# A change to a kernel

A Trainium2 kernel in raw Bass. Each change is traced through the code before it is run; then its result is given, and at the end why.

## The inputs

From the reference program:

~~~python
D_MODEL = 1024
BATCH = 1
SEQ = 512
DEPTH = 1
N_META = 16
BLOCK_Q = 128
EPS = 1e-6
NEG_INF = -1e30
SSM_WIDTH = D_MODEL // 2
SSM_GROUP = 16
SSM_GROUPS = SSM_WIDTH // SSM_GROUP
SSM_STATE = 64
DT_MIN = 1e-3
DT_MAX = 1e-1
ATT_HEADS = 4
QK_DIM = 64
V_DIM = 2 * QK_DIM
ATT_WIDTH = ATT_HEADS * V_DIM
QK_COLS = ATT_HEADS * 2 * QK_DIM
IN_COLS = SSM_WIDTH + 2 * QK_COLS + ATT_WIDTH + 2 * D_MODEL
SPLITS = (SSM_WIDTH,
          SSM_WIDTH + QK_COLS,
          SSM_WIDTH + 2 * QK_COLS,
          SSM_WIDTH + 2 * QK_COLS + ATT_WIDTH,
          SSM_WIDTH + 2 * QK_COLS + ATT_WIDTH + D_MODEL)
D_FF = ((8 * D_MODEL // 3 + 127) // 128) * 128
CONV_W = 3
DEPTH_2 = 2
GLA_HEADS = 4
GLA_DK = D_MODEL // 2 // GLA_HEADS
GLA_DV = D_MODEL // GLA_HEADS
GLA_GATE_RANK = 16
GLA_TAU = 16.0
GLA_CHUNK = 64
NSA_HEADS = 16
NSA_GROUPS = 4
NSA_HPG = NSA_HEADS // NSA_GROUPS
NSA_HEAD_DIM = D_MODEL // NSA_HEADS
CMP_BLOCK = 32
CMP_STRIDE = 16
CMP_HIDDEN = 256
SLC_BLOCK = 64
def setup_inputs(seed=0):
    out = dict(first_inputs(seed))
    for name, value in second_inputs(seed + 1).items():
        if name != "x":
            out[name + "_2"] = value
    return out
def setup_inputs(seed=0):
    import zlib
    import numpy as np
    out = dict(_drawn_inputs(seed))
    spreads = {}
    factors = {'ssm_a_re': 200.0,
     'ssm_glu_b': 8.0,
     'conv_b': 3.193,
     'gla_norm_g_2': 3.464,
     'nsa_cmp_pe_2': 3.792,
     'ssm_a_im': 10.739,
     'ssm_log_dt': 2.73,
     'ssm_b_re': 11.721,
     'ssm_b_im': 19.061,
     'ssm_c_re': 11.363,
     'ssm_c_im': 14.065}
    for name, (base, spread) in spreads.items():
        noise = np.random.default_rng([zlib.crc32(name.encode()), seed]).standard_normal(out[name].shape)
        drawn = base * np.exp(spread * noise) if base else spread * noise
        out[name] = __import__('jax').numpy.asarray(drawn.astype(out[name].dtype))
    for name, factor in factors.items():
        out[name] = (out[name] * factor).astype(out[name].dtype)
    return out
~~~

## The kernel

This version passes the check below. Parts that the changes do not touch are left out, as marked.

~~~python
from contextlib import ExitStack, contextmanager
import itertools
import math
import numpy as np
import concourse.bass as bass
from concourse import mybir
F32 = mybir.dt.float32
I32 = mybir.dt.int32
U32 = mybir.dt.uint32
F32R = mybir.dt.float32r
ALU = mybir.AluOpType
ACT = mybir.ActivationFunctionType
# ... lines 13 to 189 left out
class Program:
    def __init__(self, nc, A, places1, places2, root):
        self.nc, self.A, self.p1, self.p2, self.root, self.stage_sems = nc, A, places1, places2, root, []
        self.offset = {}
        self.ps = root.enter_context(nc.psum_tensor("ps", [P, 8, 512], F32))
# ... lines 195 to 225 left out
    def sb(self, ctx, name, shape, dt=F32):
        self.offset[name] = -(-self.nc.sbuf_base // 32) * 32
        return ctx.enter_context(self.nc.sbuf_tensor(name, shape, dt))
# ... lines 229 to 297 left out
        n = x[0].shape[1]
        for k in range(n):
            for a, b in THREE:
                ins = self.nc.tensor.matmul(out, w[a][:, k, col:col + m], x[b][:, k].bitcast(F32R),
                                            start=(k == 0 and a == b), stop=(k == n - 1 and a == 1))
        return ins.then_inc(done, 1)
    def tm_product3(self, pe, S, q0, n, x, read, done, bank_free):
        for i in range(n):
            w = S.both(pe, q0 + i, slab_view(2, D))
            for kk in range(2):
                k = 2 * i + kk
                for t in range(TT):
                    if k == 0:
                        bank_free(t)
                    for a, b in THREE:
                        for hf in range(2):
                            ins = self.nc.tensor.matmul(self.ps[:, 2 * t + hf, :], x[a][:, k, P * t:P * (t + 1)].bitcast(F32R),
                                                        w[b][:, kk, hf * 512:hf * 512 + 512],
                                                        start=(k == 0 and a == b), stop=(k == 2 * n - 1 and a == 1))
                    if k == 2 * n - 1:
                        ins.then_inc(done, 1)
            if i < n - 1:
                ins.then_inc(read, 1)
    def norm_stage(self, tag, gam, bet, dstT=None, dstT_lo=None, to_dram=None):
        nc, ps, W, h, st = self.nc, self.ps, self.W, self.h, self.lst
        with self.new_stage() as ctx:
# ... lines 324 to 330 stand in the diff
                    for hf in range(2):
                        act.wait_ge(turned, 2 * t + hf + 1)
                        nc.scalar.copy(dstT[:, 4 * hf:4 * hf + 4, P * t:P * (t + 1)].bitcast(F32R), bank(t, hf)).then_inc(evac, 1)
            @block.vector
            def _(dve):
                def lo_part(t):
                    for hf in range(2):
                        q, c = slice(4 * hf, 4 * hf + 4), slice(P * t, P * (t + 1))
                        dve.wait_ge(evac, 2 * t + hf + 1)
                        nc.vector.tensor_tensor(dstT_lo[:, q, c].bitcast(F32R), bank(t, hf), dstT[:, q, c], ALU.subtract).then_inc(lo_out, 1)
                link = Chain(dve, own)
                dve.wait_ge(self.rooted, 2 * self.n_ln)
                for t in range(TT):
                    if t >= 2:
                        self.centre(dve, link, gam, t)
                    nc.vector.scalar_tensor_tensor(h[:, t, :], h[:, t, :], st[:, 2, t:t + 1], bet, ALU.mult, ALU.add).then_inc(normed, 1)
                    if dstT is not None and t:
                        lo_part(t - 1)
                if dstT is not None:
                    lo_part(TT - 1)
            @block.tensor
            def _(pe):
                for t in range(TT if dstT is not None else 0):
                    pe.wait_ge(normed, t + 1)
                    for k in range(KD):
                        ins = nc.tensor.transpose(ps[:, 2 * t + k // 4, (k % 4) * P:(k % 4) * P + P], h[:, t, k * P:(k + 1) * P], self.ident[:])
# ... lines 357 to 368 left out
        link(self.nc.vector.scalar_tensor_tensor(y, y, scale, new, ALU.mult, ALU.add, accum_out=st[:, 3, t:t + 1]))
# ... lines 370 to 389 left out
    def front_stage(self, m):
        nc, ps, W, A, h = self.nc, self.ps, self.W, self.A, self.h
        with self.new_stage() as ctx:
# ... lines 393 to 419 left out
            sq = sb(ctx, "fr_sq", [P, 2, T1])
# ... lines 421 to 426 left out
            (a_in, c_in, b_in, g_in, m_in, lam_in, zeroed, start, a_turned, sin_in, sin_out, padded, c_turned, c_out, rs, normed, turned, evac, low,
             lam_sum, lam_exp, proj_out, v_read, vt_built, vt_done, vt_out, r_built, k_done, k_out, x_done, x_out, x_read,
             s_out, y_done, y_out, sq_done, r_done, q_out, u_stored, k_stored, own, actown) = self.sems(
# ... lines 430 to 432 left out
                "r_done", "q_out", "u_stored", "k_stored", "own", "act_own")
            proj_done, y_in = m["proj_done"], m["y_in"]
            m["y_stored"], m["y_out"] = y_stored, y_out
            names = ("are", "aim", "ldt", "dt", "th", "mag", "lr", "li", "sn", "sh", "nre", "den", "rden",
                     "fre", "fim", "x", "kf", "r", "q", "p2", "t0", "t1", "at", "cs", "ec", "es")
            pv = {n: prm[:, i, :] for i, n in enumerate(names)}
            x_loads = [(self.ident[:], self.const(1, "ident"))] + [(h[:, t, :], A["x"][0, t * P:(t + 1) * P, :]) for t in range(TT)]
            x_loads += [(h[0:META, TT, :], A["meta_tokens"])]
            a_loads = [(an[:, 0], A["ssm_a_re"].rearrange("o (j g) p -> (o j) (g p)", g=2)),
                       (an[:, 1], A["ssm_a_im"].rearrange("o (j g) p -> (o j) (g p)", g=2)),
                       (ldt, A["ssm_log_dt"][0].partition_broadcast(P))]
            c_loads = [(craw[:, 0], A["ssm_c_re"].rearrange("o (t j) c p -> (o j c) t p", t=4)),
                       (craw[:, 1], A["ssm_c_im"].rearrange("o (t j) c p -> (o j c) t p", t=4)),
                       (parity, self.const(1, "parity"))]
            b_loads = [(braw[:, 0], A["ssm_b_re"].rearrange("o (j g) p c -> (o g p) j c", g=2)),
                       (braw[:, 1], A["ssm_b_im"].rearrange("o (j g) p c -> (o g p) j c", g=2)),
                       (dcol, A["ssm_d"].rearrange("o (t j) c -> (o j c) t", t=4)), (eye16, self.const(1, "eye16"))]
            lam_loads = [(lam4[:, i, :], A[n][0].partition_broadcast(P)) for i, n in enumerate(("lam_q1", "lam_k1", "lam_q2", "lam_k2"))]
            m_loads = [(mean64[:], self.const(1, "mean64"))]
            for i, n in enumerate(("q_norm_g", "k_norm_g")):
                for g in range(2):
                    m_loads.append((gc[64 * g:64 * g + 64, i:i + 1], A[n].rearrange("o d -> d o")))
            order = FRONT
            turn = {x[0:2]: i for i, x in enumerate(order)}
            moves = []
            for x in order:
                moves += [q[0:2] for q in x[2:] if q[0] in "cvk" or q[0:2] + x[0:2] in (("y", 0, "p", 11), ("y", 1, "t", 3), ("y", 2, "t", 8))]
                moves += [x[0:2]]
# ... lines 461 to 467 stand in the diff
                pe.wait_ge(a_in, 16 * len(a_loads))
                for i in range(2):
                    ins = nc.tensor.transpose(ps[:, 6, 16 * i:16 * i + 16], an[:, i], ident[0:16, 0:16])
                ins.then_inc(a_turned, 1)
                for i, (r, t, c0) in enumerate(TILES1):
                    pe.wait_ge(normed, i + 1)
                    for k in range(KD):
                        n4 = 2 * i + k // 4
                        if k % 4 == 0 and n4 >= 4:
                            pe.wait_ge(low, n4 - 3)
                        ins = nc.tensor.transpose(ps[:, n4 % 4, (k % 4) * P:(k % 4) * P + r], y[0:r, i % 2, k * P:(k + 1) * P], ident[0:r, 0:r])
                        if k % 4 == 3:
                            ins.then_inc(turned, 1)
                pe.wait_ge(low, 2 * len(TILES1))
                def piece(what, i):
                    U = uT[:, i].rearrange("p (g n) -> p g n", g=8)
                    if what == "c":
                        pe.wait_ge(padded, 1)
                        for part in range(2):
                            for t in range(4):
                                ins = nc.tensor.transpose(ps[:, 4 + part, t * P:(t + 1) * P], cpad[:, part, t].rearrange("p g c -> p (g c)"), ident[:])
                        ins.then_inc(c_turned, 1)
                        yield
                    elif what == "v":
                        pe.wait_ge(vt_built, i + 1)
# ... lines 493 to 593 left out
            def _(act):
# ... lines 595 to 618 left out
                for what, i in moves:
# ... lines 620 to 633 left out
                    elif what == "p":
# ... lines 635 to 637 left out
                        else:
                            if i >= 6:
                                act.wait_ge(q_out, i - 5)
# ... lines 641 to 683 left out
            def _(pool):
# ... lines 685 to 698 left out
                def normalise(i):
                    pool.wait_ge(r_done, i + 1)
                    nc.gpsimd.tensor_tensor(qkT[:, i], qkT[:, i], sq[:, i % 2], ALU.mult).then_inc(q_out, 1)
# ... lines 702 to 709 left out
                    pool.wait_ge(u_stored, 16 * (i + 1))
                    for s in range(C8):
                        pool.dma_start(uT[16 * s:16 * s + 16, i].rearrange("p (g n) -> p g n", g=8),
                                       self.s5_u[i].rearrange("(g c) s n -> s c g n", c=16)[C8 - 1 - s]).then_inc(u_in[i], 16)
                def taps(i):
                    pool.wait_ge(k_out, i + 1)
                    pool.dma_start(self.s5_k[i], Kp[:, i % 2, :]).then_inc(k_stored, 16)
                    pool.wait_ge(k_stored, 16 * (i + 1))
                    if i >= 2:
                        pool.wait_ge(y_done, i - 1)
                    for s in range(C8):
                        pool.dma_start(T[16 * s:16 * s + 16, i % 2], self.s5_k[i].rearrange("(g c) x -> c g x", c=16)[:, :, 16 * s:16 * s + P])\
                            .then_inc(t_in[i], 16)
                normalise(0)
                normalise(1)
                taps(0)
                normalise(2)
                normalise(3)
                taps(1)
                for i in range(4, 8):
                    normalise(i)
                y_home(0)
                y_home(1)
                taps(2)
                taps(3)
                pool.wait_ge(x_read, 4)
                pool.dma_start(m["alibi"][:], self.const(1, "alibi")).then_inc(m["alibi_in"], 16)
                y_home(2)
            @block.vector
            def _(dve):
                link = Chain(dve, own)
                V = nc.vector
                def round_of(x, scale):
                    link(V.tensor_scalar(pv["kf"], x, scale, 12582912.0, ALU.mult, ALU.add))
                    link(V.tensor_scalar(pv["kf"], pv["kf"], 12582912.0, None, ALU.subtract))
                def reduce_by(x, parts):
                    src = x
                    for c in parts:
                        link(V.scalar_tensor_tensor(pv["r"], pv["kf"], -c, src, ALU.mult, ALU.add))
                        src = pv["r"]
                def exp_of(dst, x):
                    link(V.tensor_scalar(pv["x"], x, -87.0, 88.0, ALU.max, ALU.min))
                    round_of(pv["x"], 1.4426950408889634)
                    reduce_by(pv["x"], (0.693359375, -2.12194440e-4))
                    link(V.tensor_scalar(pv["q"], pv["r"], 1 / 5040, None, ALU.mult))
                    for c in (1 / 720, 1 / 120, 1 / 24, 1 / 6, 1 / 2, 1.0):
                        link(V.scalar_tensor_tensor(pv["q"], pv["q"], c, pv["r"], ALU.add, ALU.mult))
                    link(V.tensor_scalar(pv["kf"], pv["kf"], 127.0, 8388608.0, ALU.add, ALU.mult))
                    link(V.tensor_copy(ki[:], pv["kf"]))
                    link(V.scalar_tensor_tensor(dst, pv["q"], 1.0, ki[:].bitcast(F32), ALU.add, ALU.mult))
                def mul(d, a, b):
                    link(V.tensor_tensor(d, a, b, ALU.mult))
                def product(dr, di, ar_, ai_, br_, bi_, t):
                    mul(dr, ar_, br_)
                    mul(t, ai_, bi_)
                    link(V.tensor_tensor(dr, dr, t, ALU.subtract))
# ... lines 766 to 956 left out
                for n, (to, frm) in enumerate(x_loads):
                    sp.dma_start(to, frm).then_inc(x_in[n], 16)
                for to, frm in c_loads:
                    sp.dma_start(to, frm).then_inc(c_in, 16)
                sp.dma_start(g1, A["norm1_g"][0].partition_broadcast(P)).then_inc(g_in, 16)
                W.send(sp)
    def attend_stage(self, m):
        nc, ps, W = self.nc, self.ps, self.W
        units = [(hd, i) for hd in range(H1) for i in range(TT + 1)]
        shape = [(META, META, 0)] + [(P, META + P * i, META + P * (i - 1)) for i in range(1, TT + 1)]
        KT = [(META, 0)] + [(P, META + P * t) for t in range(TT)]
        N = len(units)
        turns = N + 3
        load = [2 + sum(3 + shape[units[u][1]][1] / 100 for u in (it, it - 1) if 0 <= u < N) for it in range(turns)]
        upto = [round(32 * sum(load[0:it]) / sum(load)) for it in range(turns + 1)]
        halves = [range(upto[it], upto[it + 1]) for it in range(turns)]
        turn_of = {hh: it for it in range(turns) for hh in halves[it]}
        with self.new_stage() as ctx:
            S, gT = m["S"], m["gT"]
            s = self.sb(ctx, "da_s", [P, 3, 2, T1])
            w = self.sb(ctx, "da_w", [P, 2, T1])
            wT = self.sb(ctx, "da_wT", [P, 2, 5, P])
            st = self.sb(ctx, "da_st", [P, 3, 8])
            alibi = m["alibi"]
            m_done, s_done, s_read, maxed, exped, w_done, t_done, t_out, o_done, o_out, own = self.sems(
# ... lines 982 to 988 stand in the diff
                    if it < N:
                        hd, i = units[it]
                        nq, nk, q0 = shape[i]
                        if it:
                            pe.wait_ge(s_read, it)
                        for j in range(2):
                            q, k = (qk[64 * j:64 * j + 64, 4 * x + hd] for x in range(2))
                            ins = nc.tensor.matmul(ps[0:nq, j, 0:min(nk, 512)], q[:, q0:q0 + nq], k[:, 0:min(nk, 512)], start=True, stop=True)
                        if nk > 512:
                            for j in range(2):
                                q, k = (qk[64 * j:64 * j + 64, 4 * x + hd] for x in range(2))
                                if j:
                                    pe.wait_ge(m_done, hd + 1)
                                ins = nc.tensor.matmul(ps[0:nq, 4, META * j:META * j + nk - 512], q[:, q0:q0 + nq], k[:, 512:nk], start=True, stop=True)
                                if j == 0:
                                    ins.then_inc(m_done, 1)
                        ins.then_inc(s_done, 1)
                        yield
                    u = it - 2
                    if 0 <= u < N:
                        hd, i = units[u]
                        nq, nk, q0 = shape[i]
                        pe.wait_ge(w_done, u + 1)
                        if u:
                            pe.wait_ge(t_out, u)
# ... lines 1014 to 1137 left out
    def mix_stage(self, m):
        nc, ps, W, A, h = self.nc, self.ps, self.W, self.A, self.h
        with self.new_stage() as ctx:
# ... lines 1141 to 1157 left out
            c_, ge = (uflat[:, D * i:D * i + D].rearrange("p (a c) -> p a c", a=2) for i in range(2))
            a_sb = [m["alibi"][:, 0:2 * AW], h[:, TT, 0:2 * AW]]
            xs0, xs1 = self.over("fd_xs0", [P, 2, SEQ], "n2_g"), self.over("fd_xs1", [P, 2, 2, SEQ], "uT", (FFN_LINE - self.offset["uT"]) % LINE)
            xh0 = self.over("fd_xh0", [P, 2, SEQ], "mx_yl", 2 * T1 * 4 + (FFN_LINE - self.offset["mx_yl"] - 2 * T1 * 4) % LINE)
            xs = [(xh0[:], xs0[:]), (xs1[:, 0], xs1[:, 1])]
            xh, xl = dense(hT), dense(hlo)
            g_more = self.over("ffgT_more", [P, 8, T1], "mx_yh")
            def glu(i, n=1):
                y, i = (gT, i) if i < 16 else (g_more, i - 16)
                return y[:, i:i + n, 0:SEQ]
            (loaded2, h_added, rs, normed, turned, xt_hi, xt_lo, o_read, a_done, a_out, b_done, c_done, ge_done, g_done, f_hi, f_lo,
             xs_hi, xs_lo, dn_read, y_done, y_added, x_turned, x_hi, x_lo, o_done) = self.sems(
                "ff", "loaded", "h_added", "rs", "normed", "turned", "xt_hi", "xt_lo", "o_read", "a_done", "a_out", "b_done", "c_done",
                "ge_done", "g_done", "f_hi", "f_lo", "xs_hi", "xs_lo", "dn_read", "y_done", "y_added", "x_turned", "x_hi", "x_lo", "o_done")
            loads2 = [(g2[:], A["norm2_g"][0].partition_broadcast(P))]
            loads2 += [(cw[:, j, :], A["conv_w"][0, j].rearrange("(t p) -> p t", p=P)) for j in range(3)]
            loads2.append((cw[:, 3, :], A["conv_b"][0].rearrange("(t p) -> p t", p=P)))
            turns = mix_turns()
            NA = 2 * H1
            at = {x: c for c, x in enumerate(turns)}
            KT = [(META, 0, TT)] + [(P, META + P * t, t) for t in range(TT)]
            NK = len(KT)
            three = [m["ws"][:, 0], m["ws"][:, 1], m["spare"]]
            n_up = [n for p in self.n_up for n in p]
            NU, ND = len(n_up), len(self.n_dn)
            ff_read = [(a_done, q + 2) if q % 2 == 0 else (b_done, q + 1) for q in range(NU)] + [(dn_read, i + 1) for i in range(ND)]
# ... lines 1184 to 1190 stand in the diff
                return ps[:, y_pair[t] + hf, :].rearrange("p (k c) -> p k c", k=4)
            def pair(c):
                return ps[:, 2 * (c % 4):2 * (c % 4) + 2, 0:HALF]
            def home(i):
                return (hT[:, 4 + i], hlo[:, 4 + i]) if i < 4 else (yh[:, i - 4], yl[:, i - 4])
            @block.tensor
            def _(pe):
                def product(c, w, col, x, n):
                    for hf, (a, e) in enumerate(HALVES):
                        for k in range(n):
                            for wa, xa in THREE:
                                ins = nc.tensor.matmul(ps[:, 2 * (c % 4) + hf, 0:HALF], w[wa][:, k, col:col + P], x[xa][:, k, a:e].bitcast(F32R),
                                                       start=(k == 0 and wa == xa), stop=(k == n - 1 and wa == 1))
                    ins.then_inc(pr_done, 1)
                pe.wait_ge(loaded, 16 * len(loads))
                for c, (what, i) in enumerate(turns):
                    if 4 <= c < NA:
                        pe.wait_ge(u_out if turns[c - 4][0] == "u" else m_out, turns[c - 4][1] + 1)
                    elif NA <= c < NA + 4:
                        pe.wait_ge(u_out if turns[c - 4][0] == "u" else m_out, turns[c - 4][1] + 1)
                    elif c >= NA + 4:
                        pe.wait_ge(dve_out, c - 3 - NA)
                    if what == "m":
                        pe.wait_ge(sq_done, i + 1)
                        for hf, (a, e) in enumerate(HALVES):
                            ins = nc.tensor.matmul(ps[:, 2 * (c % 4) + hf, 0:HALF], mean128[:], sq[:, i, a:e], start=True, stop=True)
# ... lines 1217 to 1560 left out
    def gla_project(self, m):
        nc, ps, W, A, h = self.nc, self.ps, self.W, self.A, self.h
        with self.new_stage() as ctx:
# ... lines 1564 to 1574 left out
            state = kt[:, 0:2].rearrange("p a (b c) -> p (a b) c", c=256)
            gn = sb(ctx, "gl_gn", [P, 2])
            eps = sb(ctx, "gl_eps", [P, 1])
            ws = self.sb_line(ctx, "gp_ws", [P, 2, 2, 2048], 0)
            sq = kt[:, 2:4]
            loaded, start, qk_done, qk_out, low_done, low_out, z_done, z_out, e_done, cs_done, eb_done, dd_done, et_done, \
                v_read, v_done, v_out, r_done, r_out, hi_done, lo_done, e_free, own, actown, kt_done, kt_out, s_done, s_out, kv_done, st_done, \
                o_done, o_out, sq_done, sq_sum, mean_done, mean_out, rs, o_ready, oh_done, ol_done, go_read, y_done, y_out = self.sems(
                    "gp", "loaded", "start", "qk_done", "qk_out", "low_done", "low_out", "z_done", "z_out", "e_done",
                    "cs_done", "eb_done", "dd_done", "et_done", "v_read", "v_done", "v_out", "r_done", "r_out",
                    "hi_done", "lo_done", "e_free", "own", "act_own", "kt_done", "kt_out", "s_done", "s_out", "kv_done", "st_done",
                    "o_done", "o_out", "sq_done", "sq_sum", "mean_done", "mean_out", "rs", "o_ready", "oh_done", "ol_done", "go_read", "y_done", "y_out")
            loads = [(wup, A["gla_w_gate_up_2"][0]), (bg[:], A["gla_b_gate_2"].rearrange("o (t p) -> p (o t)", p=P)),
                     (restart, self.const(2, "restart")), (mask, self.const(2, "glamask")),
                     (gn[:], A["gla_norm_g_2"].rearrange("o (a p) -> p (o a)", p=P))]
            homes, free_by = Split.in_turn(ws, 17, [(low_done, 1)] + [(qk_done, 2 * i + 2) for i in range(4)] + [(v_read, i + 1) for i in range(3)]
                                           + [(v_done, TT)] + [(r_done, 2 * i + 2) for i in range(4)] + [(go_read, i + 1) for i in range(3)])
            S = Split(W, nc, homes, self.n_glow + self.n_gqk + self.n_gv + self.n_gr + self.n_go, [KD * 16] + [2048] * 16, hi_done, lo_done,
                      free_by)
            bank = (5, 6, 7, 0, 1, 2, 3, 4)
            units = [(hd, p) for hd in range(GH) for p in range(4)]
            N = len(units)
            turns = range(-2, N + 3)
            passes = {it: range(192 * n // len(turns), 192 * (n + 1) // len(turns)) for n, it in enumerate(turns)}
            tiles_of = {it: [j for j in range(8) if it in passes and 24 * j + 23 in passes[it]] for it in range(-2, N + 6)}
            ybank = (0, 4, 6, 2)
# ... lines 1601 to 1607 stand in the diff
                return (it - 6) // 4 if 6 <= it <= N + 2 and (it - 6) % 4 == 0 else None
            @block.tensor
            def _(pe):
                self.fm_product3(S.both(pe, 0, slab_view(KD, 16)), 0, x, ps[0:16, 0, :], low_done, m=16)
                pe.wait_ge(low_out, 1)
                pe.wait_ge(loaded, 16 * len(loads))
                for hd in range(GH):
                    nc.tensor.matmul(ps[:, 1 + hd, :], wup[:, hd * P:(hd + 1) * P], glow, start=True, stop=True).then_inc(z_done, 1)
                for i in range(8):
                    w = S.both(pe, 1 + i // 2, slab_view(KD, 256))
                    if i >= 4:
                        pe.wait_ge(z_out, i - 3)
                    self.fm_product3(w, (i % 2) * P, x, ps[:, bank[i], :], qk_done)
                self.tm_product3(pe, S, 5, 4, x, v_read, v_done, lambda t: pe.wait_ge(qk_out, (5, 7, 8, 8)[t]))
                def groups(it):
                    if it < 0:
                        pe.wait_ge(e_free, 1)
                        pe.wait_ge(v_out, it + 4)
                        for hd in (2 * it + 4, 2 * it + 5):
                            for t in range(TT):
                                ins = nc.tensor.transpose(ps[:, 2 + hd, P * t:P * t + P], kt[:, hd, t * P:(t + 1) * P], self.ident[:])
                            ins.then_inc(kt_done, 1)
                        yield
                    if 0 <= it < N:
                        hd, p = units[it]
                        if it == 0:
# ... lines 1634 to 1908 left out
    def moe_stage(self, tag, units, next_held, xT, yb, first, ln_loads):
        nc, ps, W, A, h = self.nc, self.ps, self.W, self.A, self.h
        with self.new_stage() as ctx:
# ... lines 1912 to 1944 left out
            rh, rl = (ws[:, 3 + y].rearrange("p a (t c) -> p (a t) c", t=2) for y in range(2))
            normed, turned, evac, rs, rh_done, rl_done, hot, xp_done, xp_out, gate_done, gw_done, aown = self.sems(
                tag, "normed", "turned", "evac", "rs", "rh_done", "rl_done", "hot", "xp_done", "xp_out", "gate_done", "gw_done", "aown")
            ln_in, squared, lst, n_ln = self.ln_in, self.squared, self.lst, self.n_ln
            self.n_ln += 1
            hot_done, hot_out, yh_out, yl_out, back_done, centred = self.sems(
                tag, "hot_done", "hot_out", "yh_out", "yl_out", "back_done", "centred")
            LAST = NB - 2
            hot_flat = onehot[:].rearrange("p t c -> p (t c)")
            yh, yl = ([xbT[:, (LAST + n) % 2, a].rearrange("p k c -> p (k c)") for n in range(2)] for a in range(2))
            turned_hot = [hot_flat[:, SEQ:2 * SEQ], hot_flat[:, 0:SEQ]]
            def returned(t):
                return (ps[:, 0:2], ps[:, 5:7], ps[:, 3:5], ps[:, 2:8:5])[t]
            n_sent = 16 * 2 * TT
            (loaded, zeroed, ones_set, rows_in, lg_done, s_out, g_done, cum_done, gid_done, slot_done, sent, xt_done, xt_hi, xt_lo,
             hi_done, lo_done, slab_read, sg_out, h_done, t_done, t_hi, t_lo, d_done, y_out, y_in, h_out, own) = self.sems(
                tag, "loaded", "zeroed", "ones_set", "rows_in", "lg_done", "s_out", "g_done", "cum_done", "gid_done", "slot_done",
                "sent", "xt_done", "xt_hi", "xt_lo", "hi_done", "lo_done", "slab_read", "sg_out", "h_done", "t_done",
                "t_hi", "t_lo", "d_done", "y_out", "y_in", "h_out", "own")
            x_in, y_stored = self.sems(tag + "_x_in", 0, 1), self.sems(tag + "_y_stored", 0, 1)
            loads = [(wr[:, :, 0:NE], A["moe_w_router_2"].rearrange("(k p) e -> p k e", p=P)),
                     (br[:], A["moe_b_router_2"].partition_broadcast(P)),
                     (mc[:], A["const2"][:, c0:c1])]
            xbank = (0, 1, 2, 3, 6, 7, 2, 3)
            NU = len(units)
            slabs = sorted(n for u in units for n in u)
# ... lines 1971 to 1977 stand in the diff
            def _(pe):
                for t in range(TT + 2):
                    if t < TT:
                        pe.wait_ge(normed, t + 1)
                        for k in range(KD):
                            b = 2 * (t % 2) + k // 4
                            if t >= 2 and k % 4 == 0:
                                pe.wait_ge(evac, 2 * (t - 2) + k // 4 + 1)
                            ins = nc.tensor.transpose(ps[:, b, P * (k % 4):P * (k % 4) + P], h[:, t, k * P:(k + 1) * P], self.ident[:])
                            if k % 4 == 3:
                                ins.then_inc(turned, 1)
                    if t == 1:
                        pe.wait_ge(loaded, 16 * len(loads))
                        pe.wait_ge(ones_set, 3)
                    u = t - 1
                    if 0 <= u < TT:
                        pe.wait_ge(evac, 2 * u + 2)
                        if u >= 2:
                            pe.wait_ge(part_out, u - 1)
                        for k in range(KD):
                            g = 32 * (k % 4)
                            ins = nc.tensor.matmul(ps[g:g + 32, 6 + u % 2, 0:P], wr[:, k, :], xT[:, k, P * u:P * (u + 1)],
                                                   start=(k < 4), stop=(k >= 4))
                        ins.then_inc(part_done, 1)
                    u = t - 2
                    if u >= 0:
# ... lines 2004 to 2481 left out
    def nsa_project(self, m):
        nc, ps, W, A, h = self.nc, self.ps, self.W, self.A, self.h
        with self.new_stage() as ctx:
            sb = self.sb
            x, kd = (m["xh"], m["xl"]), m["kd"]
            raw, t2 = (m["gb"][:, i].rearrange("p (a c) -> p a c", a=2) for i in range(2))
            cos, sin = h[:, TT, 0:SEQ], h[:, TT, SEQ:2 * SEQ]
            swap = sb(ctx, "np_swap", [P, P])
            pe_ = sb(ctx, "np_pe", [P, 32])
            kc = m["o"][:].rearrange("p (a b) (c d n) -> p a b c d n", a=2, c=2, d=2)
            ws = self.sb_line(ctx, "np_ws", [P, 2, 2, 2048], 0)
            by_feature = m["vsw"][0:48, TT - 1, :]
            loaded, pr_done, raw_out, sw_done, rope_done, kc_out, dup, paired, own, cosd, g_done, g_out, g_turned, v_done, v_out, hi_done, lo_done = \
                self.sems("np", "loaded", "pr_done", "raw_out", "sw_done", "rope_done", "kc_out", "dup", "paired", "own", "cos_done",
                          "g_done", "g_out", "g_turned", "v_done", "v_out", "hi_done", "lo_done")
            normed, turned, x_hi, x_lo = self.sems("np", "normed", "turned", "x_hi", "x_lo")
            loads = [(cos, self.const(2, "cos")), (sin, self.const(2, "sin")), (swap[:], self.const(2, "swap"))]
            loads += [(pe_[64 * g:64 * g + 64, :], A["nsa_cmp_pe_2"].rearrange("o t d -> d (o t)")) for g in range(2)]
            rope = [(self.n_nq[i // 2], i % 2, ("q", i)) for i in range(8)]
            flat = [(self.n_nkv[j], i, (j, i)) for j in range(2) for i in range(2)]
            rope2 = [(self.n_nkv[2 + j], i, ("k", j, i)) for j in range(2) for i in range(2)]
            tiles = [("flat", *x) for x in flat] + [("rope", *x) for x in rope2] + [("rope", *x) for x in rope]
            NT = len(tiles)
            nrope = [sum(t[0] == "rope" for t in tiles[:i]) for i in range(NT + 1)]
            q_place, k_place = (self.over("np_" + n, [P, 2, 2048], n)[:] for n in ("nqT", "nkd"))
            homes = [ws[:, 0], ws[:, 1], q_place, k_place, ws[:, 0], ws[:, 1], q_place] + [ws[:, i % 2] for i in range(4)]
            free_by = [None, None, None, None, (v_done, TT), (v_done, TT), (g_done, 1)] + [(pr_done, n) for n in (4, 6, 10, 12)]
# ... lines 2509 to 2515 stand in the diff
            def _(pe):
                def turn_tile(t):
                    pe.wait_ge(normed, t + 1)
                    if t >= 2:
                        pe.wait_ge(x_lo, 2 * (t - 1))
                    for k in range(KD):
                        ins = nc.tensor.transpose(turned_bank(t, k // 4)[:, k % 4, :], h[:, t, k * P:(k + 1) * P], self.ident[:])
                        if k % 4 == 3:
                            ins.then_inc(turned, 1)
                def values(t):
                    pe.wait_ge(x_lo, 2 * t + 2)
                    for j in range(2):
                        w = S.both(pe, j, slab_view(KD, 256))
                        for k in range(KD):
                            for a, b in THREE:
                                ins = nc.tensor.matmul(ps[:, t, 256 * j:256 * j + 256], x[a][:, k, P * t:P * (t + 1)].bitcast(F32R),
                                                       w[b][:, k, :], start=(k == 0 and a == b), stop=(k == KD - 1 and a == 1))
                    ins.then_inc(v_done, 1)
                turn_tile(0)
                turn_tile(1)
                values(0)
                turn_tile(2)
                values(1)
                turn_tile(3)
                values(2)
# ... lines 2541 to 2697 left out
                sp.wait_ge(dup, 16 * 8)
                sp.wait_ge(paired, 16 * 32)
    def nsa_compress(self, m):
        nc, ps, W, A = self.nc, self.ps, self.W, self.A
        with self.new_stage() as ctx:
            sb = self.sb
            C4 = NG * NCMP
            hs = sb(ctx, "cm_hs", [P, 2, 256])
            h1 = sb(ctx, "cm_h1", [P, 2, C4])
            h1v = sb(ctx, "cm_h1v", [P, 2, NG, 4, 32])
            w2k = sb(ctx, "cm_w2k", [P, 2, P])
            w2v = sb(ctx, "cm_w2v", [P, 2, 64])
            raw = sb(ctx, "cm_raw", [P, C4])
            t1 = sb(ctx, "cm_t1", [P, NG, NCMP])
            cs = sb(ctx, "cm_cs", [P, 2 * NCMP])
            swap = sb(ctx, "cm_swap", [P, P])
            loaded, h_done, h_out, turned, h1_out, rep_done, k_done, k_out, sw_done, v_done, v_out, zeroed, own = self.sems(
                "cm", "loaded", "h_done", "h_out", "turned", "h1_out", "rep_done", "k_done", "k_out", "sw_done", "v_done", "v_out",
                "zeroed", "own")
            causal = sb(ctx, "cm_causal", [P, P])
            anyb = sb(ctx, "cm_any", [P, TT])
            t_loaded = self.sem("cm_t_loaded")
            tables = [(causal[:], self.const(2, "causal")), (m["cmask"][:], self.const(2, "cmpmask").rearrange("p (t n) -> p t n", t=TT)),
                      (anyb[:], self.const(2, "cmpany"))]
            w2 = A["nsa_w_cmp_k2_2"][0].rearrange("(k p) d -> p k d", p=P)
            loads = [(w2k[:, :, 0:64], w2), (w2k[:, :, 64:128], w2),
# ... lines 2724 to 2730 stand in the diff
                    n = self.n_cmp[kv][q]
                    W.arrived(pe, n)
                    w = slab_view(8, 256)(W.slot(n))
                    for k in range(8):
                        ins = nc.tensor.matmul(ps[:, kv, 0:256], m["kpair"][kv][q][:, P * k + q:P * k + q + P], w[:, k, :],
                                               start=(q == 0 and k == 0), stop=(q == 1 and k == 7))
                    if q == 0:
                        W.retire(n, ins)
                    else:
                        ins.then_inc(h_done, 1)
                        W.retired_by(n, h_done, kv + 1)
                def turn(kv):
                    pe.wait_ge(h_out, kv + 1)
                    for k in range(2):
                        ins = nc.tensor.transpose(ps[:, 2 + kv, P * k:P * (k + 1)], hs[:, kv, P * k:P * (k + 1)], self.ident[:])
                    ins.then_inc(turned, 1)
                hidden(0, 0)
                hidden(0, 1)
                hidden(1, 0)
                turn(0)
                hidden(1, 1)
                pe.wait_ge(loaded, 16 * len(loads))
                pe.wait_ge(h1_out, 1)
                for k in range(2):
                    ins = nc.tensor.matmul(ps[:, 4, 0:C4], w2k[:, k, :], h1[:, k], start=(k == 0), stop=(k == 1))
                ins.then_inc(k_done, 1)
# ... lines 2757 to 2818 left out
            @block.sync
            def _(sp):
                W.send(sp)
    def nsa_attention(self, m):
        nc, ps, W = self.nc, self.ps, self.W
        with self.new_stage() as ctx:
            sb = self.sb
            qT, kd, vsw, gates, vc, pcT, kcT = m["qT"], m["kd"], m["vsw"], m["gates"], m["vc"], m["pcT"], m["kcT"]
            pc = [x.rearrange("p (h n) -> p h n", n=32) for y in (m["xT"][:, 6:8].rearrange("p a c -> p (a c)"), self.h[:, TT, :])
                  for x in (y[:, 0:512], y[:, 512:1024])]
            cst = sb(ctx, "na_cst", [P, TT, 3, NH])
            p = m["xT"][:, 0:6].rearrange("p (s e) c -> p s e c", e=2)
            pT = m["gb"][:].rearrange("p s (e c) -> p s e c", e=2)
            oh, ol = (sb(ctx, "na_" + n, [P, KD, SEQ]) for n in ("oh", "ol"))
            ws = sb(ctx, "na_ws", [P, 2, 2, 2048])
            st = sb(ctx, "na_st", [P, 4, 8])
            cb, ib, cmask = m["cb"], m["ib"], m["cmask"]
            s_done, maxed, exped, scaled, t_done, t_out, pv_done, o_done, hi_out, lo_out, \
                hi_done, lo_done, w_read, y_done, centred, own = self.sems(
                    "na", "s_done", "maxed", "exped", "scaled", "t_done", "t_out",
                    "pv_done", "o_done", "hi_out", "lo_out", "hi_done", "lo_done", "w_read", "y_done", "centred", "own")
            c_zeroed, c_read, c_shifted, c_exped, c_scaled = self.sems("nc", "zeroed", "read", "shifted", "exped", "scaled")
            CT = (2, 3, 6, 7)
            product_of = {16 if u == 0 else 8 * u + 12: u for u in range(NH // 2)}
            units = [(u, j, i) for u in range(NH // 2) for j in range(2) for i in (3, 2, 1, 0)]
            N, PAIR = len(units), 8
# ... lines 2845 to 2851 stand in the diff
                        pe.wait_ge(exped, 2 * N)
                        pe.wait_ge(lo_out, KD - 1)
                    elif t == 2:
                        pe.wait_ge(t_out, 2 * N)
                    elif t == 3:
                        pe.wait_ge(lo_out, KD)
                return free
            @block.tensor
            def _(pe):
                for it in range(N + 5):
                    if it < N:
                        u, j, i = units[it]
                        nk = P * (i + 1)
                        if it >= 2:
                            pe.wait_ge(exped, 2 * (it - 1))
                            if it - 2 in CT:
                                pe.wait_ge(c_read, CT.index(it - 2) + 1)
                        for e in range(2):
                            r = slice(64 * e, 64 * e + 64)
                            nc.tensor.matmul(ps[:, 2 * (it % 2) + e, 0:nk], qT[r, u, P * i:P * (i + 1)],
                                             kd[r, j, u // 2, 0:nk], start=True, stop=False)
                        for e in range(2):
                            ins = nc.tensor.matmul(ps[:, 2 * (it % 2) + e, P * i:nk], ib[:], cb[:], start=False, stop=True)
                        if it in CT:
                            c = CT.index(it)
                            for v in range(NH // 2):
# ... lines 2878 to 3029 left out
        self.ctx, self.x = ctx, x
    def close(self):
        self.ctx.close()
def build(nc, A, out, places1, places2):
    with ExitStack() as root:
        root.enter_context(nc.allow_non_contiguous_dma(reason="small parameters"))
        K = Program(nc, A, places1, places2, root)
        ctx = root.enter_context(ExitStack())
        ctx.enter_context(nc.sbuf_tensor("xT_gap", [P, 224 // 4], F32, side="right"))
        held = Held(ctx, *(ctx.enter_context(nc.sbuf_tensor(n, [P, KD, T1], F32, side="right")) for n in ("xT_hi", "xT_lo")))
# ... lines 3040 to 3059 left out
~~~

## The check

Each version is built for the chip and then run in the instruction-level simulator with its race detector on. The run must end, and the outputs must be finite and agree with the reference within bounds. A version can fail by a data race, a semaphore race, a deadlock, NaN or inf, wrong values, a read of memory that it has not written, or a refusal by the build. The simulator fills memory that was never written with NaN and refuses most reads of bytes that still belong to an earlier tile.

## Change 1, to the kernel above

~~~diff
--- before.py
+++ after.py
@@ -324,7 +324,7 @@
             normed, turned, evac, lo_out, own = self.sems(tag, "normed", "turned", "evac", "lo_out", "own")
             def bank(t, hf):
                 return ps[:, 2 * t + hf, :].rearrange("p (k c) -> p k c", k=4)
-            block = ctx.enter_context(nc.Block())
+            block = ctx.enter_context(nc.Block(no_gpsimd_drain=True))
             @block.scalar
             def _(act):
                 for t in range(TT if dstT is not None else 0):
@@ -461,7 +461,7 @@
                 moves += {("p", 6): [("x", 0)], ("m", 3): [("x", 1)], ("t", 1): [("x", 2)], ("t", 6): [("x", 3)]}.get(x[0:2], [])
             moves += [("y", 3)]
             KT = [(META, 0)] + [(P, META + P * t) for t in range(TT)]
-            block = ctx.enter_context(nc.Block())
+            block = ctx.enter_context(nc.Block(no_gpsimd_drain=True))
             @block.tensor
             def _(pe):
                 pe.wait_ge(x_in[0], 16)
@@ -982,7 +982,7 @@
                 "da", "m_done", "s_done", "s_read", "maxed", "exped", "w_done", "t_done", "t_out", "o_done", "o_out", "own")
             gate_done, gate_out = m["gate_done"], m["gate_out"]
             qk, v, oT, hT, hlo = m["qkT"], m["v"], m["oT"], m["hT"], m["hlo"]
-            block = ctx.enter_context(nc.Block())
+            block = ctx.enter_context(nc.Block(no_gpsimd_drain=True))
             @block.tensor
             def _(pe):
                 def attention(it):
@@ -1184,7 +1184,7 @@
             F = Split(W, nc, [three[q % 3] for q in range(NU + ND)], n_up + self.n_dn, [2048] * (NU + ND), f_hi, f_lo,
                       [(pr_done, at["a", 7] + 1), (o_read, 1), (o_read, 2)] + ff_read[0:NU + ND - 3])
             y_pair = (4, 2, 0, 6)
-            block = ctx.enter_context(nc.Block())
+            block = ctx.enter_context(nc.Block(no_gpsimd_drain=True))
             def turn_bank(x, hf, n=P):
                 return ps[:, 4 + 2 * (x % 2) + hf, :].rearrange("p (k c) -> p k c", k=4)[:, :, 0:n]
             def out_bank(t, hf):
@@ -1601,7 +1601,7 @@
             centred, zeroed = self.sems("gl", "centred", "zeroed")
             self.zeros_in = self.sem("zeros_in")
             self.n_ln += 1
-            block = ctx.enter_context(nc.Block())
+            block = ctx.enter_context(nc.Block(no_gpsimd_drain=True))
             def rows(n):
                 return slice(64 * (n % 2), 64 * (n % 2) + 64)
             def head_of(it):
@@ -1971,7 +1971,7 @@
             at = {n: q for q, n in enumerate(slabs)}
             NQ = len(slabs)
             down = [n in {u[2] for u in units} for n in slabs]
-            block = ctx.enter_context(nc.Block())
+            block = ctx.enter_context(nc.Block(no_gpsimd_drain=True))
             def part(q, y):
                 return ws[:, q % SPLITS, y].bitcast(F32R)
             @block.tensor
@@ -2509,7 +2509,7 @@
             S = Split(W, nc, homes, self.n_nv + [self.n_gate] + self.n_nkv + self.n_nq, [2048] * 2 + [KD * 48] + [2048] * 8,
                       hi_done, lo_done, free_by)
             FIRST = 3
-            block = ctx.enter_context(nc.Block())
+            block = ctx.enter_context(nc.Block(no_gpsimd_drain=True))
             def turned_bank(t, hf):
                 return ps[:, 4 + 2 * (t % 2) + hf, :].rearrange("p (k c) -> p k c", k=4)
             @block.tensor
@@ -2724,7 +2724,7 @@
                      (w2v[:], A["nsa_w_cmp_v2_2"][0].rearrange("(k p) d -> p k d", p=P)),
                      (cs[:, 0:NCMP], self.const(2, "coscmp")), (cs[:, NCMP:2 * NCMP], self.const(2, "sincmp")),
                      (swap[:], self.const(2, "swap"))]
-            block = ctx.enter_context(nc.Block())
+            block = ctx.enter_context(nc.Block(no_gpsimd_drain=True))
             @block.tensor
             def _(pe):
                 def hidden(kv, q):
@@ -2845,7 +2845,7 @@
             homes, free_by = Split.in_turn(ws, 4, [(w_read, q + 1) for q in range(4)])
             S = Split(W, nc, homes, self.n_no, [2048] * 4, hi_done, lo_done, free_by)
             self.n_ln += 1
-            block = ctx.enter_context(nc.Block())
+            block = ctx.enter_context(nc.Block(no_gpsimd_drain=True))
             def banks_free(pe):
                 def free(t):
                     if t == 0:
~~~

### Trace

1. The hunks in order; each replaces `nc.Block()` by `nc.Block(no_gpsimd_drain=True)` and changes nothing else.
- norm_stage: banks `2 * t + hf`, semaphores normed, turned, evac, lo_out.
- front_stage: Pool work on qkT, sq, uT, T, s5_k, y_home and alibi.
- attend_stage: da_s, da_w, da_wT, banks 0, 1, 4 and others.
- mix_stage: hT, hlo, yh, yl, pr_done, the `Split` F.
- gla_project: kt, ws, e_free, zeros_in.
- moe_stage: ws, onehot, xbT, x_in, y_stored.
- nsa_project: nqT, nkd, dup, paired.
- nsa_compress: cm_* tiles, kpair, loaded.
- nsa_attention: na_* tiles, st, ws, exped, lo_out.
No shape, index, bank, tile or named semaphore changes. The keyword names one engine's drain at the end of a block.

2. What can change is Pool's state when a block ends. Inside a block the instruction streams and waits are as before, so no count in a loop moves. Two kinds of Pool work can be outstanding at the end: compute instructions, and DMAs whose descriptors Pool issued. Anything consumed later needs a wait that covers it or the closing synchronisation.

3. norm_stage. The printed bodies are act, dve and pe. For t=0 PE waits `normed` 1 and transposes into banks 0 and 1; act waits `turned` 1 and 2; DVE waits `evac` 1 and 2 for `lo_part(0)`. For t=2 the values are normed 3, turned 5 and 6, evac 5 and 6. For t=3 they are 4, 7 and 8, 7 and 8. No Pool instruction is among the printed lines of this block, so its drain orders none of these accesses.

4. front_stage, DMAs. `taps(i)` stores `Kp[:, i % 2, :]` with `k_stored` and Pool itself executes `pool.wait_ge(k_stored, 16 * (i + 1))`: 16 for i=0, 32 for i=1, 64 for i=3. The waits separate the stores, so only one is counted at a time. The store is landed before T is loaded. The T loads raise `t_in[i]`, one semaphore per i, eight DMAs giving 128. T slot reuse waits `y_done` i-1: 1 for i=2, 2 for i=3. `y_done` counts the product's use of T, so if PE waited `t_in[3]`, the last T load is finished too. The PE wait for `t_in` stands in lines left out.

5. The last printed Pool DMAs are alibi and `y_home(2)`. Alibi raises `m["alibi_in"]`, a semaphore held in m and thus meant to outlive the stage. Its destination is `m["alibi"]`, also held beyond the stage. Could attention read it early? The reader's wait is in omitted lines of attend_stage. A DMA needs its full 16 for completion, per the Trainium skill's DMA page, and a semaphore kept for the purpose carries that. Likewise `m["y_stored"], m["y_out"] = y_stored, y_out` passes y_home's semaphores on. The bodies are not printed, so these closures are partial.

6. front_stage, Pool compute. `normalise(i)` waits `r_done` i+1, multiplies qkT[:, i] by sq[:, i % 2], and raises `q_out`. Act waits `q_out` i-5 for p index i>=6: 1 at i=6, 3 at i=8, 6 at i=11. So the printed act wait never covers counts 7 and 8, from normalise(6) and normalise(7). Attention reads `qk[64 * j:64 * j + 64, 4 * x + hd]`; with hd=3, x=1 this is slot 7, and hd=2, x=1 is slot 6.

7. Does anything else order slots 6 and 7? After normalise(7) Pool issues y_home(0), y_home(1), taps(2), taps(3), waits `x_read` 4, then alibi and y_home(2). Each of these is triggered from the same queue. The Trainium skill's PSUM page says the GpSimdE queue is strict FIFO, but the GPSIMD page warns that consecutive Pool instructions are not a barrier between the eight cores, and completion gates only what waits on the semaphore. Queue order alone therefore does not make normalise(7) complete for PE. A wait on `q_out` 8, or a barrier that still waits for Pool's compute, would supply it.

8. The wait of 8 could stand among the omitted lines of front_stage or attend_stage; attend_stage's printed semaphore list makes no q_out and takes only gate_done and gate_out from m. The keyword's own effect on the closing barrier is also not printed. Whether it drops only the wait on Pool's descriptor generation or every wait on Pool's engine cannot be read here. The suspicion stays open and counts as the main risk. In time it is remote: taps(2) and taps(3) wait for DMAs that follow normalise(7) by a long way, though elapsed time is no order.

9. attend_stage and mix_stage. The printed ordering uses s_read, m_done, w_done, t_out for attention: it=1 waits s_read 1, it=3 waits 3 and w_done 2, t_out 1. In mix, PE waits u_out or m_out for c from 4, later dve_out c-3-NA with NA=8, so c=12 waits 1. `Split` homes are freed by pr_done, o_read, a_done, b_done and dn_read, named counts. In mix, the conversions of F's slabs raise f_hi and f_lo, and PE consumes every one of them before the block's products end. Those closures do not rest on a block drain.

10. gla_project and moe_stage. In gla, 17 slabs go through `hi_done`, `lo_done`, with products read by `S.both`. `self.zeros_in` is a semaphore on self, so a transfer that crosses the stage keeps its own signal. In moe, `x_in` and `y_stored` are separate from compute semaphores; their last waits are omitted.

11. nsa_project ends with `sp.wait_ge(dup, 16 * 8)` and `sp.wait_ge(paired, 16 * 32)`, 128 and 512. These are explicit waits of SP for the DMAs counted on dup and paired, whichever queue issued them. SP then joins the end of the block, so these DMAs are landed without Pool's drain.

12. nsa_compress: PE waits `loaded` at `16 * len(loads)`, the tables have `t_loaded`. nsa_attention: `it>=2` waits `exped` 2*(it-1), 2 at it=2, 126 at it=64 does not occur because N=64, the last being it=63 with 124. Final product banks wait `exped` 128 and lo_out 7 or 8. These orders come from named counts.

13. Weighing. No stream inside a block changes, hence no deadlock or changed value on its own. Memory sizes are untouched, and the keyword is passed in one uniform form. The only fault class with a path is a data race after a block, the riskiest access being attention's PE read of qkT slots 6 and 7 after normalise(6) and (7). The printed act wait reaches 6 only. Against it stands that cross-stage transfers visibly carry their own semaphores and nsa_project waits for its DMAs explicitly, a style that does not lean on Pool's drain, and that the block's end still synchronises the engines. The forecast is a pass, with a race as the alternative.

Verdict before the run: it passes the check (chance of passing: 77 in 100).

### Result

The version failed with a data race.

~~~text
RaceCondition: Single-core race (core 0)
WRITE(da_wT) without proper synchronization with prior op READ(fr_sq) which is Pool instruction #84, but this WRITE is only synchronized with Pool instructions through #83.
Prior Instruction I-1613 :  PL TensorTensor wait:S[fr_r_done]>=7 out=[dt.float32@qkT_set+3168:[[4224, 128], [1, 528]]] in=[dt.float32@qkT_set+3168:[[4224, 128], [1, 528]], dt.float32@fr_sq_set:[[1056, 128], [1, 528]]] op=AluOpType.mult  update:S[fr_q_out]++1
Current Instruction I-3451 : ACT TensorCopy wait:S[da_t_done]>=1 out=[dt.float32@da_wT_set:[[1280, 16], [1, 16]]] in=[dt.float32@ps_set+1024:[[4096, 16], [1, 16]]]  update:S[da_t_out]++1
~~~

## Trying a fix

Steps 6 to 8 found it: Pool #84 is `normalise(6)`, waiting `fr_r_done` 7. Its `fr_sq` read, not only its `qkT` write, is unordered; ACT's `da_wT` write reuses those bytes. A closing SP wait for `q_out` 8 covers both last calls for every later engine.

~~~diff
--- before.py
+++ after.py
@@ -961,4 +961,5 @@
                 sp.dma_start(g1, A["norm1_g"][0].partition_broadcast(P)).then_inc(g_in, 16)
                 W.send(sp)
+                sp.wait_ge(q_out, 8)
     def attend_stage(self, m):
         nc, ps, W = self.nc, self.ps, self.W
~~~

Eight calls of `normalise` raise `q_out` to exactly 8, so SP observes both last multiplications and carries that through the closing barrier. The wait follows all SP work printed for the stage, so a cycle is unlikely, and no memory is added. The main risk is a second unobserved Pool tail in a left-out body of a later stage, hidden so far by this first race. Chance of passing: 72 in 100.

The patched version passed the check.

The run confirms that a wait for `q_out` 8 in SP's stream, carried by the block's closing synchronisation, orders both last products before the next stage. It cures the fault; the patched version was not run on a chip. All nine keyword changes stay, none tested alone. It gives up SP's freedom to reach the block's end before Pool's last two products, and through the closing synchronisation the other engines wait for them too. The try's "Steps 6 to 8 found it" goes too far: they found the unobserved product, but not its read of `fr_sq` or the write of `da_wT`. The same wait at the end of ACT's body would likely serve.

## Why change 1 failed

The check counts a Pool instruction as complete only for an engine that knows it complete by a wait or a drain of Pool, its own or one carried to it. That rule is read from the message and from the pass before the change, and the Trainium skill's GPSIMD page agrees on the wait. The code of `nc.Block` is not printed; that its default end drained Pool is inferred from the keyword's name and from the pass before the change. On a chip much Pool DMA work follows the product; whether a core can lag that far was not run.

The trace in hindsight. Steps 6 and 7 did the right arithmetic: the printed ACT wait stops at 6, and queue order is not completion. They followed only the output, qkT slots 6 and 7, and not the input `sq[:, i % 2]`. Step 13 then let "the block's end still synchronises the engines" outweigh that, assuming that a block's end without the drain covers Pool's compute in flight. Step 8 had said that exactly this could not be read.

No step asked who reuses a finished stage's tiles. `sq = sb(ctx, "fr_sq", [P, 2, T1])` and `wT = self.sb(ctx, "da_wT", [P, 2, 5, P])` sit in separate `with self.new_stage() as ctx:` scopes, so the second may take the first's bytes. Step 9 closed attend_stage on counts such as t_out and w_done, none of which carries a Pool read from the stage before. Its conclusion that those closures do not rest on a block drain was therefore false for attend_stage. Step 2 had already narrowed the question to what is "consumed later", which leaves out a later write over bytes that Pool still reads.

The qkT suspicion is unconfirmed rather than wrong, since the message does not name that pair. In the patched version SP's wait for 8 covers it as well.

To carry over. When the Pool drain at a block's end is removed, find for each engine the highest count of Pool's compute increments that reaches it, by its own wait or by one carried to it. For Pool's compute instructions above that count, and for each Pool DMA whose full semaphore value does not reach the engine, check the inputs against the engine's later writes, tiles placed on freed bytes included, and the outputs against its later reads and writes.
